# A change to a kernel

A Trainium2 kernel in Tile. Each change is traced through the code before it is run; then its result is given, and at the end why.

## The inputs

From the reference program:

~~~python
D_MODEL = 2048
BATCH = 1
SEQ = 256
DEPTH = 1
N_MIXERS = 2
EXPAND = 2
BRANCH_WIDTH = EXPAND * D_MODEL
SC_WIDTH = 3
LRU_CONV_WIDTH = 4
LRU_HEAD_DIM = 256
LRU_HEADS = BRANCH_WIDTH // LRU_HEAD_DIM
RGLRU_C = 8.0
N_CONV_LAYERS = (DEPTH + 1) // N_MIXERS
N_LRU_LAYERS = DEPTH // N_MIXERS
EPS = 1e-6
kernel_name = "hybrid_shortconv_rglru_adaln"
_drawn_inputs = setup_inputs
def setup_inputs(seed: int = 0) -> dict:
    key = jax.random.key(seed)
    ks = jax.random.split(key, 24)
    D, E, H, Dh = D_MODEL, BRANCH_WIDTH, LRU_HEADS, LRU_HEAD_DIM
    nA, nB = N_CONV_LAYERS, N_LRU_LAYERS
    f32 = jnp.float32
    n = lambda k, shape, s: jax.random.normal(k, shape, f32) * s
    x = jax.random.normal(ks[0], (BATCH, SEQ, D), f32)
    c = jax.random.normal(ks[1], (BATCH, D), f32)
    norm_g = 1.0 + n(ks[2], (DEPTH, D), 0.02)
    ada_w = n(ks[3], (DEPTH, D, 3 * D), 0.5 * D ** -0.5)
    ada_b = n(ks[4], (DEPTH, 3 * D), 0.02)
    sc_w_in = n(ks[5], (nA, D, 4 * E), D ** -0.5)
    sc_conv_w = n(ks[6], (nA, SC_WIDTH, E), SC_WIDTH ** -0.5)
    sc_w_out = n(ks[7], (nA, E, D), E ** -0.5)
    lru_w_in = n(ks[8], (nB, D, 2 * E), D ** -0.5)
    lru_conv_w = n(ks[9], (nB, LRU_CONV_WIDTH, E), LRU_CONV_WIDTH ** -0.5)
    lru_conv_b = n(ks[10], (nB, E), 0.02)
    lru_w_a = n(ks[11], (nB, H, Dh, Dh), Dh ** -0.5)
    lru_b_a = n(ks[12], (nB, H, Dh), 0.02)
    lru_w_x = n(ks[13], (nB, H, Dh, Dh), Dh ** -0.5)
    lru_b_x = n(ks[14], (nB, H, Dh), 0.02)
    a_pow_c = jax.random.uniform(ks[15], (nB, E), f32, minval=0.9, maxval=0.999)
    a0 = a_pow_c ** (1.0 / RGLRU_C)
    lru_lambda = jnp.log(a0) - jnp.log1p(-a0)
    lru_w_out = n(ks[16], (nB, E, D), E ** -0.5)
    final_g = 1.0 + n(ks[17], (D,), 0.02)
    return {
        "x": x, "c": c, "norm_g": norm_g, "ada_w": ada_w, "ada_b": ada_b,
        "sc_w_in": sc_w_in, "sc_conv_w": sc_conv_w, "sc_w_out": sc_w_out,
        "lru_w_in": lru_w_in, "lru_conv_w": lru_conv_w, "lru_conv_b": lru_conv_b,
        "lru_w_a": lru_w_a, "lru_b_a": lru_b_a, "lru_w_x": lru_w_x, "lru_b_x": lru_b_x,
        "lru_lambda": lru_lambda, "lru_w_out": lru_w_out, "final_g": final_g,
    }
def setup_inputs(seed=0):
    import zlib
    import numpy as np
    out = dict(_drawn_inputs(seed))
    spreads = {}
    factors = {'norm_g': 5.944, 'ada_b': 2.767, 'final_g': 2.829}
    for name, (base, spread) in spreads.items():
        noise = np.random.default_rng([zlib.crc32(name.encode()), seed]).standard_normal(out[name].shape)
        drawn = base * np.exp(spread * noise) if base else spread * noise
        out[name] = __import__('jax').numpy.asarray(drawn.astype(out[name].dtype))
    for name, factor in factors.items():
        out[name] = (out[name] * factor).astype(out[name].dtype)
    return out
~~~

## The kernel

This version passes the check below.

~~~python
from contextlib import ExitStack, contextmanager
import concourse.bass as bass
import concourse.tile as tile
from concourse import mybir
from concourse._compat import with_exitstack
from concourse.masks import make_identity
F32 = mybir.dt.float32
F32R = mybir.dt.float32r
AF = mybir.ActivationFunctionType
ALU = mybir.AluOpType
P = 128
D = 2048
E = 4096
T = 256
KT = D // P
NCT = E // P
TT = T // P
EPS = 1e-6
CT = 4
NCH = 4
NS = CT * NCH
ADA = [2] * 8
QUARTERS = (1, 2, 3, 0)
SLOT = 2048
ASLOT = 1024
NSLOT = KT // CT + 4 * NCH
LOAD = 0.19
ALOAD = 1.55
PRODUCTS = 0.343
VBLOCK = 0.143
VPIECE = 1.5
VSUM = 1.22
SBLOCK = 0.119
SCOPY = 1.03
SSEED = 2.05
WLAG = 6.0
ALAG = 9.0
WAHEAD = 14.0
AAHEAD = 6.0
RAW0 = 22.9
FIRST = 24.0
ISSUE_US = 2.0
TURN_US = 1.0
EARLY_US = 2.0
CONV_AT = 44
LOAD_US = 2.65
PIECE_US = 1.47
PRODUCT_US = 0.1133
HI_US = 1.9
LO_US = 2.28
SUM_US = 1.5
STALL_US = 0.4
AHEAD_US = 3.0
ADD_US = 1.22
COPY_US = 1.03
TOTAL_US = 1.9
FEATURE_US = 0.5
SHARE = 1.5
PACE = (0, 0, 1, 1, 2, 2, 2, 2, 2, 1)
def plan():
    steps, ready = [], [0.0] * ADA[0]
    done = {}
    pieces = [(sum(ADA[:g]), nk, i) for g, nk in enumerate(ADA) if g for i in range(4 * nk)]
    load, pe, dve, act = 0.0, 4.0, 0.0, 0.0
    burst = SLOT // P
    credit = 0.0
    def ada():
        nonlocal load, dve
        piece = pieces.pop(0)
        load = max(load, dve - AAHEAD) + ALOAD
        dve = max(dve, load + 2.0) + VPIECE
        if piece[2] == 4 * piece[1] - 1:
            ready.extend([dve + ALAG] * piece[1])
        return piece
    def products(n, need):
        nonlocal load, pe, dve, act, credit
        between = []
        load = max(load, pe - WAHEAD)
        pe = max(pe, need, load + min(n, burst) * LOAD + WLAG) + n * PRODUCTS
        for s0 in range(0, n, burst):
            sn = min(burst, n - s0)
            load += sn * LOAD
            act = max(act, load + 2.0) + sn * SBLOCK
            dve = max(dve, load + 2.0) + sn * VBLOCK
            credit += SHARE * sn / burst
            between.append([])
            while pieces and credit >= 1.0:
                credit -= 1.0
                between[-1].append(ada())
        return between
    order = [((ch, ch + 1), q) for ch in range(0, NCH, 2) for q in QUARTERS]
    new = [((0,), QUARTERS[0]), ((1,), QUARTERS[0])] + order[1:]
    while new or any(k < KT for k in done.values()):
        before = []
        hi = sum(r <= pe for r in ready)
        if new:
            p = new.pop(0)
            k0 = done[p] = 0
            if p not in order:
                del done[p]
                done[order[0]] = hi
        else:
            old = [p for p in order if done[p] < KT]
            p = old[0] if hi == KT else min(old, key=lambda p: done[p])
            k0 = done[p]
            while hi == k0:
                while len(ready) == hi:
                    before.append(ada())
                    credit -= 1.0
                pe = max(pe, ready[hi])
                hi = sum(r <= pe for r in ready)
        between = products((hi - k0) * CT * len(p[0]), ready[hi - 1])
        hows = []
        for _ in p[0]:
            seed = k0 > 0 and act < dve
            if k0 == 0:
                act += SCOPY
            elif seed:
                act += SSEED
            else:
                dve += VSUM
            hows.append(seed)
        steps.append((before, *p, k0, hi, hows, between))
        if p in order:
            done[p] = hi
    blocks = [b for step in steps for b in step[-1]][: len(PACE)]
    some = [piece for b in blocks for piece in b]
    for b, n in zip(blocks, PACE):
        b[:], some = some[:n], some[n:]
    blocks[-1].extend(some)
    return steps
@with_exitstack
def short_conv_layer(ctx: ExitStack, tc: tile.TileContext, x, c, norm_g, ada_w, ada_b, w_in, conv_w, w_out, final_g, out):
    nc = tc.nc
    PSUM = bass.MemoryType.PSUM
    line = ctx.enter_context(tc.tile_pool(name="line", bufs=1, side="right"))
    line.tile([P, 56], F32, tag="line", name="line")
    const = ctx.enter_context(tc.tile_pool(name="const", bufs=1))
    const.tile([P, 32], F32, tag="line0", name="line0")
    adap = ctx.enter_context(tc.tile_pool(name="adap", bufs=2))
    wpool = ctx.enter_context(tc.tile_pool(name="wpool", bufs=2))
    psum = ctx.enter_context(tc.tile_pool(name="psum", bufs=3, space=PSUM))
    hpool = ctx.enter_context(tc.tile_pool(name="hpool", bufs=1, side="right"))
    line2 = ctx.enter_context(tc.tile_pool(name="line2", bufs=1, side="right"))
    line2.tile([P, 48], F32, tag="line2", name="line2")
    slots = ctx.enter_context(tc.tile_pool(name="slots", bufs=NSLOT, side="right"))
    def slot(shape, name, dtype=F32):
        return slots.tile(shape, dtype, tag="slot", name=name)
    def raw_tile(name):
        return wpool.tile([P, SLOT], F32, tag="raw", name=name, bufs=3)
    after = mybir.DependencyInfo(mybir.DependencyClass.NoSync, mybir.DependencyReason.DATA)
    @contextmanager
    def in_order():
        traced = nc.cur_bb.bb.instructions
        n = len(traced)
        yield
        last = {}
        for ins in list(traced[n:]):
            if ins.engine in last:
                tc.add_manual_dep(ins, last[ins.engine], after, reason="in order")
            last[ins.engine] = ins.name
        ended.update(last)
    @contextmanager
    def behind(last, advance=False):
        traced = nc.cur_bb.bb.instructions
        n = len(traced)
        yield
        for ins in list(traced[n:]):
            if ins.engine in last:
                tc.add_manual_dep(ins, last[ins.engine], after, reason="behind")
        if advance:
            last.update((ins.engine, ins.name) for ins in list(traced[n:]) if ins.engine in last)
    @contextmanager
    def later(n):
        now = tc.cur_priority
        tc.cur_priority = now + n
        yield
        tc.cur_priority = now
    def first_load(raw, k):
        col = QUARTERS[0] * E
        nc.sync.dma_start(raw[:, k * CT * P : (k + 1) * CT * P], w_in[0, k * P : (k + 1) * P, col : col + CT * P])
    ended = {}
    pinned = ctx.enter_context(ExitStack())
    pinned.enter_context(in_order())
    rows1 = const.tile([80, P], F32, tag="rows1", name="rows1")
    rows2 = const.tile([96, P], F32, tag="rows2", name="rows2")
    HX = D // 2
    GIVE = 300
    IDLE = (2, 2, 3, 2, 2, 2, 1, 1)
    xt = [[slot([P, HX], f"x{t}{dh}") for dh in range(2)] for t in range(TT)]
    for t in range(TT):
        for dh in range(2):
            nc.sync.dma_start(xt[t][dh], x[t * P : (t + 1) * P, dh * HX : (dh + 1) * HX])
    nc.scalar.dma_start(rows1[64:80, :], c.rearrange("o (k p) -> (o k) p", p=P))
    adas = ada_w[0].rearrange("(k p) (s f) -> p k s f", p=P, s=3)
    NK0 = ADA[0]
    first_ada = []
    for n in range(KT // 4):
        at = wpool.tile([P, SLOT], F32, tag=("lo", "hi")[n % 2], name="at0", bufs=3)
        at = at.rearrange("p (k s f) -> p k s f", k=4, s=2)
        if n == 0:
            wpool.tile([P, 32], F32, tag="line3", name="line3", bufs=1)
        for j, kk in ((0, 2), (2, 2)) if n < 3 else ((0, 2), (2, 1), (3, 1)):
            for s in range(2):
                nc.sync.dma_start(at[:, j : j + kk, s, :], adas[:, 4 * n + j : 4 * n + j + kk, s, 0 : NK0 * P])
        first_ada.extend(at[:, i] for i in range(4))
    raw0 = slot([P, NK0 * CT * P], "raw0")
    for k in range(NK0):
        first_load(raw0, k)
    ident = const.tile([P, P], F32, tag="ident", name="ident")
    make_identity(nc, ident)
    nc.gpsimd.dma_start(rows1[0:16, :], norm_g.rearrange("o (k p) -> (o k) p", p=P))
    nc.gpsimd.dma_start(rows1[16:48, :], ada_b[0:1, 0 : 2 * D].rearrange("o (k p) -> (o k) p", p=P))
    ones_e = const.tile([P, P], F32R, tag="ones", name="ones")
    ones = ones_e.bitcast(F32)
    nc.vector.memset(ones, 1.0)
    eps_t = const.tile([P, 1], F32, tag="eps", name="eps_t")
    nc.vector.memset(eps_t, EPS)
    vec = const.tile([P, 48], F32, tag="vec", name="vec")
    cw = const.tile([P, 96], F32, tag="cw", name="cw")
    silu_c = const.tile([P, KT], F32, tag="silu", name="silu_c")
    def turn(rows, lo, n, dst):
        tp = psum.tile([P, 512], F32, tag="sm", name="tp_v", bufs=2)[:, : n - lo]
        nc.tensor.transpose(tp, rows[lo:n, :], ident[lo:n, lo:n])
        if dst is not None:
            nc.vector.tensor_copy(dst, tp)
        return tp
    turned = [psum.tile([P, CT, T], F32, tag="mm", name="tp_x") for _ in range(3)]
    ones_r = slot([P, 2 * T], "ones_r", F32R)
    nc.vector.memset(ones_r.bitcast(F32), 1.0)
    def idle(n, where):
        for _ in range(IDLE[n]):
            both = ones_r.bitcast(F32) if n < 3 else ones_r
            nc.tensor.matmul(where[:, 0:2, :], both[:, 0:P], both, start=True, stop=True, skip_group_check=True)
    warm = const.tile([P, 1], F32, tag="warm", name="warm")
    silu = nc.scalar.activation(silu_c, turn(rows1, 64, 80, None), AF.Silu)
    root = nc.scalar.activation(warm, eps_t, AF.Sqrt)
    tc.add_manual_dep(root.ins, silu.ins.name, after, reason="one change of table")
    idle(0, turned[2])
    tp_v = turn(rows1, 0, 48, None)
    gT = vec[:, 0:16]
    b_shift = vec[:, 16:32]
    b_scale1 = vec[:, 32:48]
    b_both = vec[:, 16:48].rearrange("p (s k) -> p s k", s=2)
    sh_sc = const.tile([P, KT // 2, 2], F32, tag="shsc", name="sh_sc")
    idle(1, turned[2])
    idle(2, turned[2])
    ssq = const.tile([P, 2, TT], F32, tag="ssq", name="ssq")
    rstd = const.tile([P, TT], F32, tag="rstd", name="rstd")
    junk = hpool.tile([P, TT, HX], F32, tag="big", name="junk")
    for t in range(TT):
        for dh in range(2):
            if t == 0:
                sq = nc.scalar.activation(junk[:, t], xt[t][dh], AF.Square, accum_out=ssq[:, dh, t : t + 1])
                tc.add_manual_dep(sq.ins, root.ins.name, after, reason="one change of table")
            else:
                nc.vector.scalar_tensor_tensor(
                    out=junk[:, t], in0=xt[t][dh], scalar=1.0, in1=xt[t][dh], op0=ALU.mult, op1=ALU.mult,
                    accum_out=ssq[:, dh, t : t + 1],
                )
    nc.scalar.copy(vec, tp_v)
    nc.vector.tensor_tensor(out=rstd, in0=ssq[:, 0, :], in1=ssq[:, 1, :], op=ALU.add)
    nc.scalar.activation(rstd, rstd, AF.Sqrt, bias=eps_t, scale=1.0 / D)
    nc.vector.reciprocal(rstd, rstd)
    hT = hpool.tile([P, KT, 2 * T], F32R, tag="big", name="hT")
    hh_ = hT[:, :, 0:T]
    hl_ = hT[:, :, T : 2 * T]
    xs = [slot([P, CT, T], f"xs{j}") for j in range(KT // CT)]
    def scaled_x(j):
        c = slice(j % 2 * CT * P, (j % 2 + 1) * CT * P)
        for t in range(TT):
            xp = xt[t][j // 2][:, c]
            nc.scalar.activation(xp, xp, AF.Copy, scale=rstd[:, t : t + 1])
    def turn_x(tp, j):
        for i in range(CT):
            c = slice((j % 2 * CT + i) * P, (j % 2 * CT + i + 1) * P)
            for t in range(TT):
                nc.tensor.transpose(tp[:, i, t * P : (t + 1) * P], xt[t][j // 2][:, c], ident)
    shift = const.tile([P, KT], F32, tag="shift", name="shift")
    scale = const.tile([P, KT], F32, tag="scale", name="scale")
    def modulate(k0, nk, sums):
        ks = slice(k0, k0 + nk)
        if nk == 1:
            nc.vector.tensor_scalar(
                out=scale[:, ks], in0=sums[1], scalar1=b_scale1[:, ks], scalar2=gT[:, ks], op0=ALU.add, op1=ALU.mult
            )
            nc.scalar.activation(shift[:, ks], sums[0], AF.Identity, bias=b_shift[:, ks])
        else:
            nc.vector.tensor_tensor(out=scale[:, ks], in0=sums[1], in1=b_scale1[:, ks], op=ALU.add)
            nc.vector.tensor_tensor(out=scale[:, ks], in0=scale[:, ks], in1=gT[:, ks], op=ALU.mult)
            nc.vector.tensor_tensor(out=shift[:, ks], in0=sums[0], in1=b_shift[:, ks], op=ALU.add)
        for k in range(k0, k0 + nk):
            features(k, scale[:, k : k + 1], shift[:, k : k + 1])
    def features(k, sc, sh):
        hf = xs[k // CT][:, k % CT, :]
        nc.scalar.activation(hh_[:, k], hf, AF.Identity, bias=sh, scale=sc)
        nc.vector.tensor_scalar(out=hf, in0=hf, scalar1=sc, scalar2=sh, op0=ALU.mult, op1=ALU.add)
        nc.vector.tensor_tensor(out=hl_[:, k], in0=hf, in1=hh_[:, k].bitcast(F32), op=ALU.subtract)
    def split(raw, n, lo_tag="lo"):
        hi = wpool.tile([P, SLOT], F32R, tag="hi", name="hi", bufs=3)
        lo = wpool.tile([P, SLOT], F32R, tag=lo_tag, name="lo", bufs=3)
        nc.scalar.copy(hi[:, :n], raw[:, :n])
        nc.vector.tensor_tensor(out=lo[:, :n], in0=raw[:, :n], in1=hi[:, :n].bitcast(F32), op=ALU.subtract)
        return hi, lo
    ON_PE = (7, 11, 13, 15)
    sums0 = [psum.tile([P, 2, 2 * P], F32, tag="sm", name="sum0", bufs=2)[:, :, 0:P] for _ in range(NK0)]
    gv0 = adap.tile([P, 2, 2 * P], F32, tag="gv", name="gv0")[:, :, 0 : NK0 * P]
    def sum0(k, f, rows, cols):
        for s in range(2):
            nc.tensor.matmul(
                sums0[f][:, s, :], rows[:, s, f * P : (f + 1) * P], cols,
                start=k == ON_PE[0] and s == 0, stop=k is None, skip_group_check=True,
            )
    def sum_of(n, f):
        k = ON_PE[n]
        sum0(k, f, first_ada[k], silu_c[:, k : k + 1].to_broadcast([P, P]))
    def sum0_of(n):
        for f in range(NK0):
            sum_of(n, f)
    for k in range(KT):
        c_k = silu_c[:, k : k + 1]
        if k == 0:
            nc.vector.tensor_scalar_mul(gv0, first_ada[k], c_k)
        elif k not in ON_PE:
            nc.vector.scalar_tensor_tensor(out=gv0, in0=first_ada[k], scalar=c_k, in1=gv0, op0=ALU.mult, op1=ALU.add)
    nc.vector.tensor_scalar_add(b_scale1, b_scale1, 1.0)
    scaled_x(0)
    scaled_x(1)
    turn_x(turned[0], 0)
    nc.scalar.copy(xs[0], turned[0])
    scaled_x(2)
    turn_x(turned[1], 1)
    idle(3, turned[2])
    sum0_of(0)
    scaled_x(3)
    nc.scalar.copy(xs[1], turned[1])
    turn_x(turned[2], 2)
    nc.scalar.copy(xs[2], turned[2])
    turned.append(psum.tile([P, CT, T], F32, tag="mm", name="tp_x"))
    idle(4, turned[3])
    turn_x(turned[3], 3)
    nc.scalar.copy(xs[3], turned[3])
    for k in range(NK0):
        nc.scalar.activation(xs[0][:, k, :], xs[0][:, k, :], AF.Copy, scale=gT[:, k : k + 1])
    tp_idle = psum.tile([P, CT, T], F32, tag="mm", name="tp_idle")
    sum0_of(1)
    idle(5, tp_idle)
    sum0_of(2)
    idle(6, tp_idle)
    for f in range(NK0):
        sum_of(3, f)
        sum0(None, f, gv0, ones)
    idle(7, tp_idle)
    hi0 = wpool.tile([P, SLOT], F32R, tag="hi", name="hi", bufs=3)
    lo0 = wpool.tile([P, SLOT], F32R, tag="lo", name="lo", bufs=3)
    w = CT * P
    for k in range(NK0):
        nc.vector.tensor_tensor(out=sh_sc[:, k], in0=sums0[k][:, :, 0], in1=b_both[:, :, k], op=ALU.add)
    for k in range(NK0):
        c = slice(k * w, (k + 1) * w)
        nc.scalar.copy(hi0[:, c], raw0[:, c])
        nc.vector.tensor_tensor(out=lo0[:, c], in0=raw0[:, c], in1=hi0[:, c].bitcast(F32), op=ALU.subtract)
        features(k, sh_sc[:, k, 1:2], sh_sc[:, k, 0:1])
    def taps(ct, u, cv):
        for i in range(2):
            nc.vector.scalar_tensor_tensor(
                out=u[:, 1 + i : T], in0=cv[:, 0 : T - 1 - i], scalar=cw[:, 32 - 32 * i + ct : 33 - 32 * i + ct],
                in1=u[:, 1 + i : T], op0=ALU.mult, op1=ALU.add,
            )
    def conv(ct, u, cv):
        nc.scalar.activation(u, cv, AF.Copy, scale=cw[:, 64 + ct : 65 + ct])
        taps(ct, u, cv)
    def split_y(dst, y):
        nc.scalar.copy(dst[:, :, 0, :], y)
        nc.vector.tensor_tensor(out=dst[:, :, 1, :], in0=y, in1=dst[:, :, 0, :].bitcast(F32), op=ALU.subtract)
    acc = {}
    sums = {}
    def ada_load(k0, nk, piece):
        w = nk * P
        kk = ASLOT // (2 * w)
        j = piece * kk
        at = adap.tile([P, ASLOT], F32, tag="at", name="at", bufs=4)
        at4 = at.rearrange("p (k s f) -> p k s f", k=kk, s=2)
        for s in range(2):
            nc.sync.dma_start(at4[:, :, s, :], adas[:, j : j + kk, s, k0 * P : k0 * P + w])
        return at4
    def ada_sums(k0, nk, piece, at4):
        if piece == 0:
            sums[k0] = adap.tile([P, 2, 2 * P], F32, tag="gv", name="gv")
        gv = sums[k0][:, :, 0 : nk * P]
        kk = ASLOT // (2 * nk * P)
        for i in range(kk):
            k = piece * kk + i
            c_k = silu_c[:, k : k + 1]
            if k == 0:
                nc.vector.tensor_scalar_mul(gv, at4[:, i], c_k)
            else:
                nc.vector.scalar_tensor_tensor(out=gv, in0=at4[:, i], scalar=c_k, in1=gv, op0=ALU.mult, op1=ALU.add)
    def ada_turn(k0, nk):
        tp = psum.tile([P, 4, P], F32, tag="sm", name="tp_g", bufs=2)
        gv = sums[k0][:, :, 0 : nk * P]
        for o in range(2 * nk):
            nc.tensor.transpose(tp[:, o, :], gv[:, o // nk, (o % nk) * P : (o % nk + 1) * P], ident)
        return tp
    def ada_total(nk, tp):
        gs = const.tile([P, 4], F32, tag="gs", name="gs", bufs=2)
        for o in range(2 * nk):
            nc.scalar.activation(tp[:, o, :], tp[:, o, :], AF.Copy, accum_out=gs[:, o : o + 1])
        return gs[:, 0:nk], gs[:, nk : 2 * nk]
    opener = [None]
    def product(dst, hi, lo, k, i, begins, left, ends):
        w, h = ((hi, hh_), (hi, hl_), (lo, hh_))[i]
        mm = last_mm[0] = nc.tensor.matmul(dst, w, h[:, k], start=begins and left, stop=ends, skip_group_check=True)
        if begins and left:
            opener[0] = mm
        elif begins:
            tc.add_manual_dep(mm.ins, opener[0].ins.name, after, reason="the bank's flags are cleared first")
    def chunk_products(bank, hi, lo, o0, k, k0, k1, seed=False, late=False):
        begins = k == k0 and not seed
        terms = [(m, i) for i in (0, 2, 1) for m in range(CT)] if late else [(m, i) for m in range(CT) for i in range(3)]
        for m, i in terms:
            o = slice(o0 + m * P, o0 + (m + 1) * P)
            product(bank[:, m, :], hi[:, o], lo[:, o], k, i, begins and i == 0, m % 2 == 0, k == k1 - 1 and (m, i) == terms[-1])
    last_mm = [None]
    def opening_products(bank, hi, lo, w, o0, s0, sk, k1):
        terms = [(i, m, t) for ts in ((0, 1), (2,)) for i in range(sk) for m in range(CT) for t in ts]
        for i, m, t in terms:
            o = slice(i * w + o0 + m * P, i * w + o0 + (m + 1) * P)
            k = s0 + i
            product(
                bank[:, m, :], hi[:, o], lo[:, o], k, t, k == 0 and t == 0, m % 2 == 0,
                k == k1 - 1 and (i, m, t) == terms[-1],
            )
    def keep(ch, q, k0, bank, seed=False):
        if k0 == 0 or seed:
            if k0 == 0:
                acc[ch, q] = slot([P, CT, T], f"acc{ch}{q}")
            nc.scalar.copy(acc[ch, q], bank)
        else:
            nc.vector.tensor_tensor(out=acc[ch, q], in0=bank, in1=acc[ch, q], op=ALU.add)
    flat = []
    for n, (before, chs, q, k0, k1, seeds, between) in enumerate(plan()):
        assert not before
        w = len(chs) * CT * P
        for s0, some in zip(range(k0, k1, SLOT // w), between):
            flat.append((n, chs, q, k0, k1, seeds, w, s0, min(SLOT // w, k1 - s0), some))
    N = len(flat)
    todo = [item for b, block in enumerate(flat) for item in [("w", b)] + [("a", p) for p in block[-1]]][1:]
    raws, parted = {}, {0: (hi0, lo0)}
    waiting, turning, totals, whole_sums, scaled = [], [], [], [], []
    banks = {}
    clock = dict(dma=RAW0, pe=FIRST, dve=RAW0 - ISSUE_US, act=FIRST)
    ready = [NK0]
    ys = []
    mixing = []
    whole = [0] * NCH
    def spend(engine, us, since=0.0):
        clock[engine] = max(clock[engine], since) + us
        return clock[engine]
    last_load = [None]
    def issue():
        while todo:
            free = [i for i, (kind, item) in enumerate(todo) if not held(kind, item)]
            if not free or free[0] and todo[free[0]][0] == "a":
                return
            kind, item = todo.pop(free[0])
            if kind == "w":
                _, chs, q, _, _, _, w, s0, sk, _ = flat[item]
                n = sk * w
                col = q * E + chs[0] * CT * P
                raws[item] = raw_tile("raw_s")
                last_load[0] = nc.sync.dma_start(
                    raws[item][:, :n].rearrange("p (k f) -> p k f", k=sk),
                    w_in[0, s0 * P : (s0 + sk) * P, col : col + w].rearrange("(k p) f -> p k f", p=P),
                )
                raws[item, "at"] = spend("dma", LOAD_US * n / SLOT, clock["dve"] + ISSUE_US)
            else:
                at4 = ada_load(*item)
                waiting.append((item, at4, spend("dma", PIECE_US, clock["dve"] + ISSUE_US)))
    def held(kind, item):
        return item > 3 and item - 3 not in parted if kind == "w" else len(waiting) == 4
    def high(b):
        _, _, _, _, _, _, w, _, sk, _ = flat[b]
        n = sk * w
        while b not in raws:
            sum_one()
        hi = wpool.tile([P, SLOT], F32R, tag="hi", name="hi", bufs=3)
        nc.scalar.copy(hi[:, :n], raws[b][:, :n])
        spend("act", HI_US * n / SLOT, raws.pop((b, "at")))
        return hi, n, clock["act"]
    def low(b, hi, n, at):
        lo = wpool.tile([P, SLOT], F32R, tag="lo", name="lo", bufs=3)
        nc.vector.tensor_tensor(out=lo[:, :n], in0=raws.pop(b)[:, :n], in1=hi[:, :n].bitcast(F32), op=ALU.subtract)
        parted[b] = hi, lo
        spend("dve", LO_US * n / SLOT, at)
        issue()
    def sum_one():
        (k0, nk, piece), at4, at = waiting.pop(0)
        ada_sums(k0, nk, piece, at4)
        spend("dve", SUM_US, at)
        if piece == 4 * nk - 1:
            turning.append((k0, nk, clock["dve"]))
        issue()
    def sum_some(end, stall):
        while waiting and waiting[0][2] <= clock["dve"] + stall and max(clock["dve"], waiting[0][2]) + SUM_US <= end:
            sum_one()
    def turn_sums(by):
        while turning and turning[0][2] <= by:
            k0, nk, _ = turning.pop(0)
            totals.append((k0, nk, ada_turn(k0, nk)))
    def total_sums():
        while totals:
            k0, nk, tp = totals.pop(0)
            whole_sums.append((k0, nk, ada_total(nk, tp)))
            spend("act", TOTAL_US, clock["pe"])
    def all_scales():
        while whole_sums:
            k0, nk, (sums_shift, sums_scale) = whole_sums.pop(0)
            ks = slice(k0, k0 + nk)
            nc.vector.tensor_tensor(out=scale[:, ks], in0=sums_scale, in1=b_scale1[:, ks], op=ALU.add)
            nc.vector.tensor_tensor(out=scale[:, ks], in0=scale[:, ks], in1=gT[:, ks], op=ALU.mult)
            nc.vector.tensor_tensor(out=shift[:, ks], in0=sums_shift, in1=b_shift[:, ks], op=ALU.add)
            spend("dve", STALL_US)
            scaled.append((k0, nk))
    def all_features():
        while scaled:
            k0, nk = scaled.pop(0)
            for k in range(k0, k0 + nk):
                features(k, scale[:, k : k + 1], shift[:, k : k + 1])
            ready[0] = k0 + nk
            spend("act", nk * FEATURE_US)
            spend("dve", 2 * nk * FEATURE_US)
    def get_ready(k):
        while ready[0] < k:
            while not turning and not totals and not whole_sums and not scaled:
                issue()
                sum_one()
            turn_sums(clock["dve"])
            total_sums()
            all_scales()
            all_features()
    passes = {block[0]: block for block in flat}
    def open_bank(n, j):
        _, chs, q, _, _, seeds, _, _, _, _ = passes[n]
        banks[n, j] = psum.tile([P, CT, T], F32, tag="mm", name="mm_s")
        if seeds[j]:
            nc.scalar.copy(banks[n, j], acc[chs[j], q])
            spend("act", COPY_US)
    def close_bank(n, j):
        _, chs, q, k0, k1, seeds, _, _, _, _ = passes[n]
        ch = chs[j]
        keep(ch, q, k0, banks[n, j], seeds[j])
        spend(*(("act", COPY_US) if k0 == 0 or seeds[j] else ("dve", ADD_US)), clock["pe"])
        whole[ch] += k1 == KT
        if k1 == KT and whole[ch] == 4:
            for h in range(0, CT, 2):
                mixing.extend(mixed(ch, h))
    def mixed(ch, h):
        cq, vq, gq, bq = (acc[ch, q][:, h : h + 2, :] for q in QUARTERS)
        cts = [(j, ch * CT + h + j) for j in range(2)]
        def taken():
            nc.vector.tensor_tensor(out=cq, in0=cq, in1=vq, op=ALU.mult)
            nc.scalar.activation(gq, gq, AF.Silu)
            for j, ct in cts:
                nc.scalar.activation(vq[:, j, :], cq[:, j, :], AF.Copy, scale=cw[:, 64 + ct : 65 + ct])
        def turned():
            for j, ct in cts:
                taps(ct, vq[:, j, :], cq[:, j, :])
            nc.vector.tensor_tensor(out=gq, in0=gq, in1=bq, op=ALU.mult)
            nc.vector.tensor_tensor(out=vq, in0=vq, in1=gq, op=ALU.mult)
            ys.append(slot([P, 2, 2, T], f"y{len(ys)}", F32R))
            nc.scalar.copy(ys[-1][:, :, 0, :], vq)
        def low():
            nc.vector.tensor_tensor(out=ys[-1][:, :, 1, :], in0=vq, in1=ys[-1][:, :, 0, :].bitcast(F32), op=ALU.subtract)
        return [(SUM_US / 2, taken), (2 * SUM_US, turned), (SUM_US / 2, low)]
    def mix_some(end):
        while mixing and clock["dve"] + mixing[0][0] <= end:
            us, do = mixing.pop(0)
            do()
            spend("dve", us)
    issue()
    clock["dve"] = FIRST
    low(1, *high(1))
    open_bank(0, 0)
    ended_pass = None
    for b, (n, chs, q, k0, k1, seeds, w, s0, sk, _) in enumerate(flat):
        us = sk * len(chs) * CT * 3 * PRODUCT_US
        begin, end = clock["pe"], clock["pe"] + us
        last = s0 + sk == k1
        for e in ("dve", "act"):
            clock[e] = max(clock[e], begin)
        early = b + 2 < N and raws.get((b + 2, "at"), begin) > begin - EARLY_US
        for closing in (early, not early):
            if closing:
                if ended_pass is not None:
                    close_bank(ended_pass, len(passes[ended_pass][1]) - 1)
                    ended_pass = None
            else:
                nxt = b + 2 < N and high(b + 2)
        if nxt:
            sum_some(nxt[2] + STALL_US, HI_US)
            all_scales()
            low(b + 2, *nxt)
        all_features()
        get_ready(s0 + sk)
        if last and n + 1 in passes:
            open_bank(n + 1, 0)
            if len(chs) == 1 and len(passes[n + 1][1]) == 2:
                open_bank(n + 1, 1)
        adds = last and len(chs) == 2 and k0 > 0 and not seeds[0]
        sum_some(end + AHEAD_US, STALL_US)
        mix_some(end + AHEAD_US)
        hi, lo = parted.pop(b)
        parted[b] = None
        for j in range(len(chs)):
            bank = banks[n, j]
            if b == 0:
                for k in range(NK0):
                    chunk_products(bank, hi, lo, k * w, k, k0, k1, late=True)
            elif k0 == 0:
                opening_products(bank, hi, lo, w, j * CT * P, s0, sk, k1)
            else:
                for i in range(sk):
                    chunk_products(bank, hi, lo, i * w + j * CT * P, s0 + i, k0, k1, seeds[j])
            if j == 0:
                clock["pe"] = begin + us / len(chs)
                turn_sums(clock["pe"] - TURN_US)
                if last and len(chs) == 2:
                    close_bank(n, 0)
                    if n + 1 in passes:
                        open_bank(n + 1, 1)
                total_sums()
        clock["pe"] = end
        if last:
            ended_pass = n
        if ready[0] == KT:
            pinned.close()
        if b == CONV_AT:
            nc.sync.dma_start(rows2[:, :], conv_w.rearrange("w (k p) -> (w k) p", p=P))
            turn(rows2, 0, 96, cw)
    close_bank(ended_pass, len(passes[ended_pass][1]) - 1)
    for us, do in mixing:
        do()
    ys.extend(slot([P, 2, 2, T], f"y{j}", F32R) for j in range(len(ys), NCT // 2))
    gates = [slot([P, 2, 512], f"gate{j}") for j in range(2)]
    zs = [slot([P, 2, 2, T], f"z{j}") for j in range(2)]
    for j in range(2):
        nc.sync.dma_start(
            gates[j].rearrange("p a f -> p (a f)"),
            ada_b[0:1, 2 * D + j * 1024 : 2 * D + (j + 1) * 1024].partition_broadcast(P),
        )
    def gate(dc):
        return gates[dc // 2][:, dc % 2, :]
    gate_todo = [(dc, j) for dc in range(4) for j in range(0, KT, 2)]
    gacc = [None]
    def gate_piece():
        if not gate_todo:
            return
        dc, j = gate_todo.pop(0)
        at = adap.tile([P, ASLOT], F32, tag="at", name="at_g", bufs=4)
        at3 = at.rearrange("p (k f) -> p k f", k=2)
        with later(GIVE):
            gate_sums(dc, j, at3)
    def gate_sums(dc, j, at3):
        at = nc.sync.dma_start(at3, adas[:, j : j + 2, 2, dc * 512 : (dc + 1) * 512])
        tc.add_manual_dep(at.ins, last_load[0].ins.name, after, reason="behind the first stage's loads")
        if j == 0:
            gacc[0] = adap.tile([P, 512], F32, tag="gv", name="gacc")
        ga = gacc[0]
        for i in range(2):
            s = silu_c[:, j + i : j + i + 1]
            if j + i == 0:
                nc.vector.tensor_scalar_mul(ga, at3[:, i, :], s)
            else:
                nc.vector.scalar_tensor_tensor(out=ga, in0=at3[:, i, :], scalar=s, in1=ga, op0=ALU.mult, op1=ALU.add)
        if j + 2 == KT:
            ps = psum.tile([P, 512], F32, tag="sm", name="ps_gate", bufs=2)
            parts = adap.tile([P, 2, 512], F32R, tag="at", name="gate_s", bufs=4)
            nc.scalar.copy(parts[:, 0], ga)
            nc.vector.tensor_tensor(out=parts[:, 1], in0=ga, in1=parts[:, 0].bitcast(F32), op=ALU.subtract)
            for i in range(2):
                nc.tensor.matmul(ps, ones_e, parts[:, i], start=i == 0, stop=i == 1)
            nc.vector.tensor_tensor(out=gate(dc), in0=ps, in1=gate(dc), op=ALU.add)
    KP = 8
    n_piece = 0
    for ct in range(NS, NCT, 2):
        for q in QUARTERS:
            bank = psum.tile([P, CT, T], F32, tag="mm", name="mm_b")[:, 0:2]
            col = q * E + ct * P
            for kp in range(0, KT, KP):
                raw = raw_tile("raw")
                nc.sync.dma_start(
                    raw.rearrange("p (k f) -> p k f", k=KP),
                    w_in[0, kp * P : (kp + KP) * P, col : col + 2 * P].rearrange("(k p) f -> p k f", p=P),
                )
                hi, lo = split(raw, SLOT)
                for m in range(2):
                    for i in range(KP):
                        k = kp + i
                        o = slice((i * 2 + m) * P, (i * 2 + m + 1) * P)
                        for j in range(3):
                            product(bank[:, m, :], hi[:, o], lo[:, o], k, j, k == 0 and j == 0, m == 0, k == KT - 1 and j == 2)
                n_piece += 1
                if n_piece % 2 == 0:
                    gate_piece()
            z = zs[q // 2][:, q % 2]
            if q == 1:
                nc.scalar.copy(z, bank)
                zc = z
            elif q == 2:
                nc.vector.tensor_tensor(out=zc, in0=bank, in1=zc, op=ALU.mult)
                for j in range(2):
                    conv(ct + j, z[:, j, :], zc[:, j, :])
                u = z
            elif q == 3:
                nc.scalar.activation(z, bank, AF.Silu)
                nc.vector.tensor_tensor(out=u, in0=u, in1=z, op=ALU.mult)
            else:
                nc.vector.tensor_tensor(out=u, in0=bank, in1=u, op=ALU.mult)
                split_y(ys[ct // 2], u)
    while gate_todo:
        gate_piece()
    big = hpool.tile([P, 4, D], F32, tag="big", name="big")
    fg = big[:, 2, :]
    for t in range(TT):
        nc.sync.dma_start(big[:, t, :], x[t * P : (t + 1) * P, :])
    nc.sync.dma_start(fg, final_g.rearrange("(o d) -> o d", o=1).partition_broadcast(P))
    fsq = const.tile([P, TT, 4], F32, tag="fsq", name="fsq")
    EP = 4
    LATE = 3
    def out_mm(po, t, ep, hi, lo):
        for i in range(EP):
            ct = ep * EP + i
            y = ys[ct // 2][:, ct % 2]
            yh = y[:, 0, t * P : (t + 1) * P]
            yl = y[:, 1, t * P : (t + 1) * P]
            o = slice(i * 512, (i + 1) * 512)
            opens = ct == 0 and dc < 3
            nc.tensor.matmul(po, yh, hi[:, o], start=opens, stop=False, skip_group_check=True)
            nc.tensor.matmul(po, yh, lo[:, o], start=False, stop=False, skip_group_check=True)
            nc.tensor.matmul(po, yl, hi[:, o], start=False, stop=ct == NCT - 1, skip_group_check=True)
    part_sum = const.tile([P, TT], F32, tag="part_sum", name="part_sum")
    def finish(t):
        fs = const.tile([P, 1], F32, tag="fs", name="fs", bufs=2)
        r = big[:, t]
        pr = big[:, 3, 1024 + t * 512 : 1536 + t * 512]
        nc.scalar.activation(pr, po[t], AF.Square, scale=D**-0.5, accum_out=fsq[:, t, 3:4])
        nc.scalar.activation(fs, fsq[:, t, 3:4], AF.Sqrt, bias=part_sum[:, t : t + 1])
        nc.vector.reciprocal(fs, fs)
        nc.scalar.activation(r[:, 512:1024], r[:, 512:1024], AF.Copy, scale=fs)
        nc.vector.tensor_scalar_mul(r[:, 0:512], r[:, 0:512], fs)
        nc.sync.dma_start(out[t * P : (t + 1) * P, 0:1024], r[:, 0:1024])
        nc.scalar.activation(r[:, 1024:1536], r[:, 1024:1536], AF.Copy, scale=fs)
        nc.vector.scalar_tensor_tensor(
            out=r[:, 1536:D], in0=po[t], scalar=fs, in1=fg[:, 1536:D], op0=ALU.mult, op1=ALU.mult
        )
        nc.sync.dma_start(out[t * P : (t + 1) * P, 1024:D], r[:, 1024:D])
    for dc in range(4):
        dcs = slice(dc * 512, (dc + 1) * 512)
        both = [psum.tile([P, TT, 512], F32, tag="mm", name="mm_o") for _ in range(1 + (dc == 3))]
        po = [both[-t][:, t] for t in range(TT)]
        n_ep = NCT // EP
        late = []
        if dc == 3:
            for t in range(TT):
                nc.scalar.copy(po[t], big[:, t, dcs])
        for ep in range(n_ep):
            first = dc == 0 and ep == 0
            raw = wpool.tile([P, SLOT], F32, tag="raw" if first else "lo", name="raw_o", bufs=3)
            nc.sync.dma_start(
                raw.rearrange("p (k f) -> p k f", k=EP),
                w_out[0, ep * EP * P : (ep + 1) * EP * P, dcs].rearrange("(k p) f -> p k f", p=P),
            )
            if dc == 3:
                raw3 = raw.rearrange("p (k f) -> p k f", k=EP)
                nc.vector.tensor_tensor(
                    out=raw3, in0=raw3, in1=gate(dc).unsqueeze(1).to_broadcast([P, EP, 512]), op=ALU.mult
                )
            hi, lo = split(raw, SLOT, "raw")
            out_mm(po[0], 0, ep, hi, lo)
            if dc == 3 and ep >= n_ep - LATE:
                late.append((ep, hi, lo))
            else:
                out_mm(po[1], 1, ep, hi, lo)
        def gated(t, bank, c0, n):
            cs = slice(dc * 512 + c0, dc * 512 + c0 + n)
            r = big[:, t, cs]
            p0 = (dc % 2) * 1024 + t * 512 + c0
            pr = big[:, 3, p0 : p0 + n]
            nc.vector.tensor_tensor(out=pr, in0=bank, in1=gate(dc)[:, c0 : c0 + n], op=ALU.mult)
            nc.vector.tensor_tensor(out=r, in0=r, in1=pr, op=ALU.add)
            nc.scalar.activation(pr, r, AF.Square, scale=D**-0.5, accum_out=fsq[:, t, dc : dc + 1])
            nc.vector.tensor_tensor(out=r, in0=r, in1=fg[:, cs], op=ALU.mult)
            if dc == 2:
                ps = part_sum[:, t : t + 1]
                nc.vector.reduce_sum(ps, fsq[:, t, 0:3], axis=mybir.AxisListType.X)
                nc.vector.tensor_scalar_add(ps, ps, EPS)
        if dc == 3:
            finish(0)
        else:
            gated(0, po[0], 0, 512)
        for ep, hi, lo in late:
            out_mm(po[1], 1, ep, hi, lo)
        if dc == 3:
            finish(1)
        else:
            gated(1, po[1], 0, 512)
_INS = ["x", "c", "norm_g", "ada_w", "ada_b", "sc_w_in", "sc_conv_w", "sc_w_out", "final_g"]
def kernel(**inputs):
    import numpy as _np
    import concourse.bacc as _bacc
    from concourse.bass_utils import run_bass_kernel_spmd as _run
    nc = _bacc.Bacc("TRN2", target_bir_lowering=False, num_devices=1)
    arrays, args = {}, []
    for name in _INS:
        a = _np.ascontiguousarray(inputs[name])
        if name in ("x", "sc_conv_w"):
            a = a.reshape(a.shape[1:])
        arrays[f"in_{name}_dram"] = a
        args.append(nc.dram_tensor(f"in_{name}_dram", a.shape, mybir.dt.from_np(a.dtype), kind="ExternalInput").ap())
    args.append(nc.dram_tensor("out_0_dram", (T, D), F32, kind="ExternalOutput").ap())
    with tile.TileContext(nc, schedule_with_timeline_sim=True) as tc:
        short_conv_layer(tc, *args)
    r = _run(nc, [arrays], core_ids=[0])
    return r.results[0]["out_0_dram"].reshape(1, T, D)
~~~

## The check

Each version is built for the chip and then run in the instruction-level simulator with its race detector on. The run must end, and the outputs must be finite and agree with the reference within bounds. A version can fail by a data race, a semaphore race, a deadlock, NaN or inf, wrong values, a read of memory that it has not written, or a refusal by the build. The simulator fills memory that was never written with NaN and refuses most reads of bytes that still belong to an earlier tile. Tile gives a tile its slot at its first write; tiles of one tag take their slots in the order in which the code first writes them, while other ready work may be reordered; a deadlock over slots is found when the kernel is built.

## Change 1, to the kernel above

~~~diff
--- before.py
+++ after.py
@@ -216,7 +216,7 @@
     nc.vector.memset(ones, 1.0)
     eps_t = const.tile([P, 1], F32, tag="eps", name="eps_t")
     nc.vector.memset(eps_t, EPS)
-    vec = const.tile([P, 48], F32, tag="vec", name="vec")
+    vec = const.tile([P, 64], F32, tag="vec", name="vec")
     cw = const.tile([P, 96], F32, tag="cw", name="cw")
     silu_c = const.tile([P, KT], F32, tag="silu", name="silu_c")
     def turn(rows, lo, n, dst):
@@ -258,7 +258,7 @@
                     out=junk[:, t], in0=xt[t][dh], scalar=1.0, in1=xt[t][dh], op0=ALU.mult, op1=ALU.mult,
                     accum_out=ssq[:, dh, t : t + 1],
                 )
-    nc.scalar.copy(vec, tp_v)
+    nc.scalar.copy(vec[:, 0:48], tp_v)
     nc.vector.tensor_tensor(out=rstd, in0=ssq[:, 0, :], in1=ssq[:, 1, :], op=ALU.add)
     nc.scalar.activation(rstd, rstd, AF.Sqrt, bias=eps_t, scale=1.0 / D)
     nc.vector.reciprocal(rstd, rstd)
@@ -300,8 +300,11 @@
         hi = wpool.tile([P, SLOT], F32R, tag="hi", name="hi", bufs=3)
         lo = wpool.tile([P, SLOT], F32R, tag=lo_tag, name="lo", bufs=3)
         nc.scalar.copy(hi[:, :n], raw[:, :n])
-        nc.vector.tensor_tensor(out=lo[:, :n], in0=raw[:, :n], in1=hi[:, :n].bitcast(F32), op=ALU.subtract)
+        last_low[0] = nc.vector.tensor_tensor(
+            out=lo[:, :n], in0=raw[:, :n], in1=hi[:, :n].bitcast(F32), op=ALU.subtract
+        )
         return hi, lo
+    last_low = [None]
     ON_PE = (7, 11, 13, 15)
     sums0 = [psum.tile([P, 2, 2 * P], F32, tag="sm", name="sum0", bufs=2)[:, :, 0:P] for _ in range(NK0)]
     gv0 = adap.tile([P, 2, 2 * P], F32, tag="gv", name="gv0")[:, :, 0 : NK0 * P]
@@ -408,6 +411,7 @@
             nc.scalar.activation(tp[:, o, :], tp[:, o, :], AF.Copy, accum_out=gs[:, o : o + 1])
         return gs[:, 0:nk], gs[:, nk : 2 * nk]
     opener = [None]
+    unopened = {}
     def product(dst, hi, lo, k, i, begins, left, ends):
         w, h = ((hi, hh_), (hi, hl_), (lo, hh_))[i]
         mm = last_mm[0] = nc.tensor.matmul(dst, w, h[:, k], start=begins and left, stop=ends, skip_group_check=True)
@@ -544,8 +548,12 @@
         _, chs, q, _, _, seeds, _, _, _, _ = passes[n]
         banks[n, j] = psum.tile([P, CT, T], F32, tag="mm", name="mm_s")
         if seeds[j]:
-            nc.scalar.copy(banks[n, j], acc[chs[j], q])
+            seed = nc.scalar.copy(banks[n, j], acc[chs[j], q])
             spend("act", COPY_US)
+            for held_seeds in unopened.values():
+                held_seeds.append(seed)
+        else:
+            unopened[n, j] = []
     def close_bank(n, j):
         _, chs, q, k0, k1, seeds, _, _, _, _ = passes[n]
         ch = chs[j]
@@ -614,6 +622,8 @@
         parted[b] = None
         for j in range(len(chs)):
             bank = banks[n, j]
+            traced = nc.cur_bb.bb.instructions
+            n_traced = len(traced)
             if b == 0:
                 for k in range(NK0):
                     chunk_products(bank, hi, lo, k * w, k, k0, k1, late=True)
@@ -622,6 +632,8 @@
             else:
                 for i in range(sk):
                     chunk_products(bank, hi, lo, i * w + j * CT * P, s0 + i, k0, k1, seeds[j])
+            for seed in unopened.pop((n, j), []) if n <= 9 else []:
+                tc.add_manual_dep(seed.ins, traced[n_traced].name, after, reason="banks are taken in turn")
             if j == 0:
                 clock["pe"] = begin + us / len(chs)
                 turn_sums(clock["pe"] - TURN_US)
@@ -652,6 +664,7 @@
     def gate(dc):
         return gates[dc // 2][:, dc % 2, :]
     gate_todo = [(dc, j) for dc in range(4) for j in range(0, KT, 2)]
+    gate_held = []
     gacc = [None]
     def gate_piece():
         if not gate_todo:
@@ -659,11 +672,20 @@
         dc, j = gate_todo.pop(0)
         at = adap.tile([P, ASLOT], F32, tag="at", name="at_g", bufs=4)
         at3 = at.rearrange("p (k f) -> p k f", k=2)
+        load = nc.sync.dma_start(at3, adas[:, j : j + 2, 2, dc * 512 : (dc + 1) * 512])
+        tc.add_manual_dep(load.ins, last_load[0].ins.name, after, reason="behind this piece's load")
+        gate_held.append((dc, j, at3))
+    def gate_sums():
+        if not gate_held:
+            return
+        traced = nc.cur_bb.bb.instructions
+        n = len(traced)
         with later(GIVE):
-            gate_sums(dc, j, at3)
-    def gate_sums(dc, j, at3):
-        at = nc.sync.dma_start(at3, adas[:, j : j + 2, 2, dc * 512 : (dc + 1) * 512])
-        tc.add_manual_dep(at.ins, last_load[0].ins.name, after, reason="behind the first stage's loads")
+            gate_summed(*gate_held.pop(0))
+        for ins in list(traced[n:]):
+            if ins.engine == last_low[0].ins.engine:
+                tc.add_manual_dep(ins, last_low[0].ins.name, after, reason="behind the low part of the next piece")
+    def gate_summed(dc, j, at3):
         if j == 0:
             gacc[0] = adap.tile([P, 512], F32, tag="gv", name="gacc")
         ga = gacc[0]
@@ -689,7 +711,7 @@
             col = q * E + ct * P
             for kp in range(0, KT, KP):
                 raw = raw_tile("raw")
-                nc.sync.dma_start(
+                last_load[0] = nc.sync.dma_start(
                     raw.rearrange("p (k f) -> p k f", k=KP),
                     w_in[0, kp * P : (kp + KP) * P, col : col + 2 * P].rearrange("(k p) f -> p k f", p=P),
                 )
@@ -701,8 +723,10 @@
                         for j in range(3):
                             product(bank[:, m, :], hi[:, o], lo[:, o], k, j, k == 0 and j == 0, m == 0, k == KT - 1 and j == 2)
                 n_piece += 1
-                if n_piece % 2 == 0:
+                if n_piece % 2:
                     gate_piece()
+                else:
+                    gate_sums()
             z = zs[q // 2][:, q % 2]
             if q == 1:
                 nc.scalar.copy(z, bank)
@@ -718,8 +742,7 @@
             else:
                 nc.vector.tensor_tensor(out=u, in0=bank, in1=u, op=ALU.mult)
                 split_y(ys[ct // 2], u)
-    while gate_todo:
-        gate_piece()
+    assert not gate_todo and not gate_held
     big = hpool.tile([P, 4, D], F32, tag="big", name="big")
     fg = big[:, 2, :]
     for t in range(TT):
~~~

### Trace

**1. Hunks in order.**
- `vec` grows from [P,48] to [P,64]; const pool, tag "vec", 192 B to 256 B.
- The copy into it becomes `vec[:, 0:48]` from `tp_v`.
- `split` records its subtract in `last_low[0]`; `last_low = [None]` is new.
- `unopened = {}` is new.
- `open_bank` keeps the seed copy, appends it to every pending list, or opens a list for an unseeded bank (tag "mm", 3 slots of 2 banks).
- The product loop notes `traced`/`n_traced` and adds NoSync edges from held seeds to the first product of a bank, only for `n <= 9`.
- `gate_piece` now only loads (tag "at", 4 slots); `gate_sums` sums from `gate_held`, with DVE edges to `last_low`.
- The second stage sets `last_load[0]` for every raw load; odd pieces load, even pieces sum.
- The final `while gate_todo` becomes an assert.

**2. Does `vec` still fit?** Bytes per partition, with 32 B padding.
- Right side: line 224, big 32768 (hT 16·512·4), line2 192, slots 20·4096 = 81920. Sum 115104.
- wpool: raw, hi and lo at 3·8192 each = 73728, plus line3 128 = 73856. adap: at 4·4096 plus gv 2·2048 = 20480.
- const: line0 128; rows1, rows2, ident, ones 2048; eps 32; vec 256; cw 384; silu 64; warm 32; shsc 64; ssq 32; rstd 32; shift 64; scale 64; gs 64; fsq 32; part_sum 32; fs 64. Sum 3392.
- Total 212832. The Trainium skill's SBUF page gives about 208 KiB usable, 224 less 16 for descriptors, so 212992. That leaves at most 160 B, where at most 224 B were left before. Any further small reservation by the builder is not printed. The fit holds on the printed numbers, narrowly.

**3. Is any part of `vec` read unwritten?** `turn(rows1, 0, 48, None)` returns [P,48], matching `vec[:, 0:48]`. Readers are `vec[:, 0:16]`, `16:32`, `32:48` and `16:48`. Columns 48 to 63 have no reader, so their NaN stays put.

**4. Can the seed edges make a cycle?** A seed is traced before the matmul it would be placed behind. Inside `in_order`, ACT work is chained, and first writes of tag "mm" follow code order. A seed held behind a matmul traced later could therefore contradict the slot order. Which edges exist depends on `plan()`, so it is run by hand.
- Pass 0: (0,), k 0–2, pe 4 → 10.26, act 5.50, dve 4.66, credit 0.75.
- Pass 1: pe 13.01, piece 1, dve 8.09.
- Pass 2: pe 19.12, pieces 2 and 3, dve 14.92.
- Pass 3: pe 25.26, piece 4. Pass 4: pe 30.75, pieces 5 and 6. Pass 5: pe 36.23, piece 7.
- Pass 6: pe 41.72; piece 8 ends at dve 34.88, so two more chunks are ready at 43.88.
- Pass 7: 43.88 > 41.72, so hi = 2; pe 47.21.
- Pass 8, ((2,3),0): 43.88 ≤ 47.21, so k 0–4, 32 products, two blocks.
- Pass 9, ((0,1),1): k 2–4. Before the hows, act 54.45 and dve 57.84, so the first is a seed; act 56.50 is still below 57.84, so the second is too.

All passes 0 to 8 have k0 = 0 and are unseeded; the first seeds are (9,0) and (9,1).

**5. Which lists are pending when those seeds are traced?** `open_bank(9, 0)` runs in the last block of pass 8 (s0 = 2). The first block (s0 = 0) already ran `unopened.pop((8, 0))` and `pop((8, 1))`. Earlier passes popped theirs in their own first blocks; passes 0 and 1 have one bank each, and pass 1 opens both (2,0) and (2,1), popped in pass 2. So `unopened` is empty at the seeds of pass 9. Entries of passes above 9 collect seeds, but `if n <= 9 else []` never uses them. No edge is added at all, and the suspected cycle has no member. `traced[n_traced]` is evaluated only inside the empty loop. The smallest margin that matters is 47.21 against 43.88, and no step above is near a tie that would change this.

**6. Gate counts.** ct runs 16, 18, …, 30 (8), times 4 quarters, times 2 kp = 64 pieces. Odd ones: 32 loads; `gate_todo` has 4·8 = 32 items. Even ones: 32 sums. First trip: piece 1 loads (0,0), piece 2 sums it and writes `gacc[0]` at j == 0. Middle: piece 15 loads (0,14), piece 16 sums it, makes `parts` and adds into `gate(0)`; piece 17 loads (1,0). Last: piece 63 loads (3,14), piece 64 sums it. Both lists are empty at the assert.

**7. Does the "at" ring still turn?** At most one load is held unsummed in trace order. First-write order is G1..G8, gate_s, G9.... gate_s needs a slot that the sums of G5 release; those sums precede it. G9 waits for the sums of G6. With `later(GIVE)` the sums run late, but they need only their at tile, `silu_c`, gacc and the edge to `last_low`. Nothing they need comes from a later gate load.

**8. Do the new edges point backwards?** `load.ins` follows the raw load of its own odd piece, traced just before. Sums on DVE follow the low part of the even piece, whose `split` was traced just before. That low part needs its raw load and its hi copy, neither of which needs the gate sums. Could a gate load on the SP queue, waiting for a slot, block the raw loads behind it? It waits for sums four loads back, whose low part uses a raw load traced earlier; no ring closes. The edges are NoSync, but data and slot waits come from the tracker, so no ordering of data rests on them.

**9. Names and data.** `last_low` is set in `split` before the first `gate_sums`. `last_load[0]` holds a load from the first stage, then each piece's. `gate_held` keeps (dc, j, at3) per item, so `for j in range(3)` cannot disturb it. Shapes and operands in `gate_summed` are unchanged; `gate(dc)` is filled by the gates DMA before the add, and after the add it is read only in the output stage.

**10. Weighing.** No fault was found. The riskiest change is the forward seed edge, closed by the pops in pass 8's first block together with `n <= 9`. Next is the narrow space left, at most 160 B. The forecast is a pass.

Verdict before the run: it passes the check (chance of passing: 90 in 100).

### Result

The version passed the check.

## Why change 1 passed

A near version deadlocked:

~~~text
DeadlockException: Deadlock detected!
Tile big_8186 (needed by I-8187, InstDMACopy from kernel.py::749) is waiting for a slot of tag 'big' (without tag= or offset=, a tile's tag is its name) of pool 'hpool' (bufs=1); all of that tag's slots are held by hT_164.
Tile raw_s_1069 (needed by I-1070, InstDMACopy from kernel.py::476) is waiting for a slot of tag 'raw' of pool 'wpool' (bufs=3); all of that tag's slots are held by raw_s_1004, raw_s_863, raw_s_935.
If the tiles on a line above must be live at the same time, raise bufs= for their tag or give some of them another tag.
  line 845, in kernel: with tile.TileContext(nc, schedule_with_timeline_sim=True) as tc:
~~~

From that version to this one:

~~~diff
--- before.py
+++ after.py
@@ -633,5 +633,5 @@
                 for i in range(sk):
                     chunk_products(bank, hi, lo, i * w + j * CT * P, s0 + i, k0, k1, seeds[j])
-            for seed in unopened.pop((n, j), []):
+            for seed in unopened.pop((n, j), []) if n <= 9 else []:
                 tc.add_manual_dep(seed.ins, traced[n_traced].name, after, reason="banks are taken in turn")
             if j == 0:
@@ -685,5 +685,5 @@
         for ins in list(traced[n:]):
             if ins.engine == last_low[0].ins.engine:
-                pass
+                tc.add_manual_dep(ins, last_low[0].ins.name, after, reason="behind the low part of the next piece")
     def gate_summed(dc, j, at3):
         if j == 0:
~~~

The place most open to failure was the new edge from each held `seed` to `traced[n_traced]`, which the code traces later than the seed. The ACT work is also chained by `in_order()`. If the product needs ACT work traced after the seed, such as features from `get_ready`, or its bank's turn comes after the seed's first write, the graph closes on itself. That rule comes from the code and the stated slot order.

The line `if n <= 9 else []` keeps it right. Passes 0 to 8 all have k0 = 0 and no seed. The first seeds, for pass 9, are traced in pass 8's second block, after its first block has popped both lists. With the limit, no seed edge is added at all.

Without the limit, lists of unseeded banks above pass 9 do get edges. The near run stopped in the first stage: `raw_s_1069` waits while `raw_s_1004`, `raw_s_863` and `raw_s_935` are never released, and `hT_164` still holds `big`, which is likely only a consequence. The message names no seed or product, so which of the two rings closed is not shown. The build found the ring, so nothing reached a chip.

The trace in hindsight. The forecast was right. Step 5 decided it: `unopened` is empty at pass 9's seeds and `n <= 9` discards the rest. A recount of `plan()` gives the same passes, 0 to 9.

Step 5's "The smallest margin that matters is 47.21 against 43.88" is false: that is 3.33, while step 4's second seed test, 56.50 against 57.84, has 1.33 to 1.34.

Step 8's "It waits for sums four loads back" is false for the loads just after a `gate_s`: G9 waits for G6, three back, as step 7 says.

The space sum recounts to 212832, leaving at most 160 bytes; the pass settles the doubt about a further unprinted reservation for this build only. The ring above pass 9 was raised in step 4 but not followed; the near run shows it matters.

To carry over. When a manual dependency makes an earlier-traced instruction wait for a later-traced one, list which passes really receive the edge. For each, check whether the later instruction needs same-engine chained work or a tag turn that follows the earlier one.
